# Gated linear attention, delta-rule and sparse-attention hybrid, with MLP blocks

A Trainium2 kernel in Tile, and a series of changes to it. Each change is traced through the code, then its result is given.

The kernel runs a gated linear attention layer, an MLP, a hybrid layer of sparse attention and a gated delta net, and a second MLP over 512 tokens in four tiles of 128. Weights arrive by DMA into the `ws` tag and are split into a high and a low float32r part (`wH`, `wL`, two buffers each), and `mm3` adds three TensorE products per contraction step in PSUM. In `gdn`, the eight heads go through as four pairs: `K`, `Q` and `V` project them, `solve` inverts 32-wide diagonal blocks on VectorE, and `R` inverts the rest and steps the state over four chunks. `merge` then combines the head outputs, kept in `od` except for heads 6 and 7, with the gates made from `zd` and the attention result in `ad`. Tracked reads and writes and slot releases per tag order the work across engines, and the `issue_after` edges order instructions on one engine.

## The inputs

The reference program's inputs, by name, type and shape:

~~~text
x: float32 [1, 512, 1024]
l0_norm_mix: float32 [1024]
l0_w_in: float32 [1024, 3088]
l0_w_gk_up: float32 [16, 512]
l0_b_gk: float32 [512]
l0_g_onorm: float32 [256]
l0_w_out: float32 [1024, 1024]
l0_norm_ffn: float32 [1024]
l0_w_ff1: float32 [1024, 4096]
l0_w_ff2: float32 [4096, 1024]
l1_norm_mix: float32 [1024]
l1_w_in: float32 [1024, 4112]
l1_b_f: float32 [16]
l1_g_q: float32 [64]
l1_g_k: float32 [64]
l1_w_out: float32 [1024, 1024]
l1_norm_ffn: float32 [1024]
l1_w_ff1: float32 [1024, 4096]
l1_w_ff2: float32 [4096, 1024]
final_norm: float32 [1024]
norm_mix_g_2: float32 [1, 1024]
w_in_2: float32 [1, 1024, 8280]
conv_w_2: float32 [1, 4, 3072]
a_log_2: float32 [1, 8]
dt_bias_2: float32 [1, 8]
gdn_norm_g_2: float32 [1, 128]
q_norm_g_2: float32 [1, 128]
k_norm_g_2: float32 [1, 128]
w_out_2: float32 [1, 1024, 1024]
norm_mlp_g_2: float32 [1, 1024]
w_mlp_up_2: float32 [1, 1024, 4096]
w_mlp_down_2: float32 [1, 4096, 1024]
~~~

## The kernel

This version passes the check below. Parts that the changes do not touch are left out, as marked.

~~~python
import numpy as np
from contextlib import ExitStack
import concourse.bass as bass
import concourse.tile as tile
from concourse import mybir
F32 = mybir.dt.float32
F32R = mybir.dt.float32r
BF16 = mybir.dt.bfloat16
U8 = mybir.dt.uint8
I32 = mybir.dt.int32
AF = mybir.ActivationFunctionType
OP = mybir.AluOpType
AX = mybir.AxisListType
PSUM = bass.MemoryType.PSUM
DRAM = bass.MemoryType.DRAM
S, D, F = 512, 1024, 4096
NT = S // 128
EPS = 1e-6
def wview(w, r0, nk, c0, nc_):
    return w[r0:r0 + nk * 128, c0:c0 + nc_].rearrange("(k p) c -> p k c", p=128)
class Ctx:
    def __init__(self, tc, stack, consts):
# ... lines 23 to 25 left out
        self.const = self.enter(tc.tile_pool(name="const", bufs=1))
        self.xp = self.enter(tc.tile_pool(name="xp", bufs=1))
        self.hp = self.enter(tc.tile_pool(name="hp", bufs=1))
        self.wp = self.enter(tc.tile_pool(name="wp", bufs=2))
        self.st = self.enter(tc.tile_pool(name="st", bufs=4))
        self.wk = self.enter(tc.tile_pool(name="wk", bufs=2))
        self.sm = self.enter(tc.tile_pool(name="sm", bufs=4))
        self.ps = self.enter(tc.tile_pool(name="ps", bufs=1, space=PSUM))
        self.dram = self.enter(tc.tile_pool(name="dr", bufs=1, space=DRAM))
        self.hT = (self.hp.tile([128, 8, S], F32R, name="hH"), self.hp.tile([128, 8, S], F32R, name="hL"))
        self.eps = {}
        for f in (1, 4):
            self.eps[f] = self.const.tile([128, 1], F32, name="eps%d" % f)
            nc.vector.memset(self.eps[f], f * EPS)
        nc.scalar.activation(self.const.tile([128, 1], F32, name="warm"), self.eps[1], AF.Sqrt)
        self.c, self.consts = {}, consts
    def load_consts(self, names):
        nc = self.nc
        for name in names:
            ap = self.consts[name]
            if name == "gmask":
                f = self.t2("gm")[:, 0:448]
                nc.gpsimd.dma_start(f, ap.rearrange("p l i -> p (l i)"))
                t = self.const.tile([128, 7, 64], U8, name="c_gmask")
                nc.gpsimd.tensor_copy(t.rearrange("p l i -> p (l i)"), f)
            else:
                t = self.const.tile(list(ap.shape), ap.dtype, name="c_" + name)
                nc.gpsimd.dma_start(t, ap)
            self.c[name] = t
    def psum(self, tag="pp", shape=(128, 512)):
        bufs = {"pp": 2, "pt": 2, "pa": 1, "pi": 1, "pr": 2}[tag]
        return self.ps.tile(list(shape), F32, name=tag, tag=tag, bufs=bufs)
    def gain(self, ap, n, eng=None):
        g = self.st.tile([128, n], F32, name="gain", tag="ws")
        (eng or self.nc.gpsimd).dma_start(g, bass.AP(tensor=ap.tensor, offset=ap.offset, ap=[[0, 128], [1, n]]))
        return g
    def split(self, H, L, src, eng=None):
        self.nc.scalar.activation(H, src, AF.Copy)
        if eng is None:
            self.nc.vector.tensor_sub(L, src, H.bitcast(F32))
        else:
            for k in range(src.shape[1]):
                eng.tensor_sub(L[:, k, :], src[:, k, :], H[:, k, :].bitcast(F32))
    def piece(self, w, r0, c0, n=512, eng=None):
        nc = self.nc
        H = self.wp.tile([128, 8, n], F32R, name="wH", tag="wH")
        L = self.wp.tile([128, 8, n], F32R, name="wL", tag="wL")
        for h in range(4):
            s = self.st.tile([128, 2, n], F32, name="ws", tag="ws")
            nc.sync.dma_start(s, wview(w, r0 + 256 * h, 2, c0, n))
            self.split(H[:, 2 * h:2 * h + 2, :], L[:, 2 * h:2 * h + 2, :], s, eng)
        return H, L
    def mm3(self, out, aH, aL, bH, bL, start, stop):
        m = self.nc.tensor.matmul
        m(out, aH, bH, start=start, stop=False)
        m(out, aL, bH, start=False, stop=False)
        m(out, aH, bL, start=False, stop=stop)
    def nat(self, a, W, t, ks=range(8), p=None):
        (aH, aL), (H, L) = a, W
        if p is None:
            p = self.psum("pp")
        for k in ks:
            ts = slice(t * 128, t * 128 + 128)
            self.mm3(p, aH[:, k, ts], aL[:, k, ts], H[:, k, :], L[:, k, :], k == 0, k == 7)
        return p
    def nat_steps(self, a, W, t):
        (aH, aL), (H, L) = a, W
        p = self.psum("pp")
        ts = slice(t * 128, t * 128 + 128)
        for k in range(8):
            self.mm3(p, aH[:, k, ts], aL[:, k, ts], H[:, k, :], L[:, k, :], k == 0, k == 7)
            yield p
    def tr(self, a, W, m, p=None, ts=slice(0, S)):
        (aH, aL), (H, L) = a, W
        if p is None:
            p = self.psum("pp")
        for k in range(8):
            ms = slice(m * 128, m * 128 + 128)
            self.mm3(p[:, ts], H[:, k, ms], L[:, k, ms], aH[:, k, ts], aL[:, k, ts], k == 0, k == 7)
        return p
    def rstd(self, ss, n, w=1, f=1, ins=False):
        r = self.sm.tile([128, w], F32, name="rs", tag="rs%d" % w)
        i = self.nc.scalar.activation(r, ss, AF.Sqrt, scale=float(f) / n, bias=self.eps[f])
        self.nc.vector.reciprocal(r, r)
        return (r, i.ins) if ins else r
    def rsqrt(self, x, y, t):
        v = self.nc.vector
        v.tensor_scalar(t.bitcast(I32), x.bitcast(I32), 1, None, op0=OP.logical_shift_right)
        v.tensor_scalar(y.bitcast(I32), t.bitcast(I32), -1.0, 1597463007.0, op0=OP.mult, op1=OP.add)
        for _ in range(3):
            v.tensor_mul(t, y, y)
            v.scalar_tensor_tensor(t, t, -0.5, x, op0=OP.mult, op1=OP.mult)
            v.scalar_tensor_tensor(y, t, 1.5, y, op0=OP.add, op1=OP.mult)
    def sumsq(self, src, n, ss=None):
        if ss is None:
            ss = self.sm.tile([128, 1], F32, name="ss", tag="ss")
            j = self.wk.tile([128, 1024], BF16, name="junk", tag="t2", bufs=5)
        else:
            j = self.wk.tile([128, 256], BF16, name="junk2", bufs=1)
        self.nc.scalar.activation(j[:, :n], src, AF.Square, accum_out=ss)
        return ss
    def t2(self, name):
        return self.wk.tile([128, 512], F32, name=name, tag="t2", bufs=5)
    def xtile(self, t):
        return self.xp.tile([128, D], F32, name="x%d" % t, tag="x%d" % t)
    def to_T(self, src, t, b):
        nc, dst = self.nc, self.hT
        p = self.psum("pt")
        for j in range(4):
            nc.tensor.transpose(p[:, j * 128:j * 128 + 128], src[:, j * 128:j * 128 + 128], self.c["ident"])
        ks, ts = slice(4 * b, 4 * b + 4), slice(t * 128, t * 128 + 128)
        pv = p.rearrange("p (j t) -> p j t", j=4)
        self.split(dst[0][:, ks, ts], dst[1][:, ks, ts], pv)
    def norm_T(self, x, gain, t):
        r = self.rstd(self.sumsq(x, D), D)
        xn = []
        for j in (slice(0, 512), slice(512, 1024)):
            xn.append(self.t2("xn"))
            self.nc.vector.scalar_tensor_tensor(xn[-1], x[:, j], r, gain[:, j], op0=OP.mult, op1=OP.mult)
        for b in range(2):
            self.to_T(xn[b], t, b)
def gla(C, x_in, P, done):
# ... lines 148 to 152 left out
    with tc.tile_pool(name="gla", bufs=1) as G:
        w_in = P["l0_w_in"]
        def w2k(name, tag):
            return G.tile([128, 4, 128], F32, name=name, tag=tag, bufs={"X": 4, "c2": 14}[tag])
# ... lines 157 to 165 left out
        wup = G.tile([16, 512], F32, name="wup")
        nc.gpsimd.dma_start(wup, P["l0_w_gk_up"])
        bgk = C.const.tile([128, 4], F32, name="bgk")
        nc.gpsimd.dma_start(bgk, P["l0_b_gk"].rearrange("(h p) -> p h", p=128))
        gon = G.tile([128, 256], F32, name="gon")
# ... lines 171 to 173 left out
        gs = C.st.tile([128, 8, 128], F32, name="ws", tag="ws")
        nc.sync.dma_start(gs, wview(w_in, 0, 8, 2960, 128))
        gH = C.wp.tile([128, 8, 128], F32R, name="wH", tag="wH")
        gL = C.wp.tile([128, 8, 128], F32R, name="wL", tag="wL")
# ... lines 178 to 181 left out
        glow = G.tile([16, S], F32, name="glow")
# ... lines 183 to 211 left out
        rg = G.tile([128, NT, D], F32, name="rg")
        def gate(p, j, t):
            r = rg[:, t, j * 512:j * 512 + 512]
            nc.scalar.activation(r, p, AF.Tanh, scale=0.5)
            nc.vector.scalar_tensor_tensor(r, r, 1.0, p, op0=OP.add, op1=OP.mult)
            r2 = r.rearrange("p (h v) -> p h v", h=2)
            nc.gpsimd.tensor_mul(r2, r2, gon[:, None, :].to_broadcast([128, 2, 256]))
        def steps():
            for t in range(NT):
                for p in C.nat_steps(hT, Wv, t):
                    yield
                nc.scalar.activation(v[t][:, 512:1024], p, AF.Copy)
            for j in range(2):
                W = C.piece(w_in, 0, 2048 + 512 * j, eng=nc.gpsimd)
                for t in range(NT):
                    for p in C.nat_steps(hT, W, t):
                        yield
                    gate(p, j, t)
        fill = steps()
        filled = [0]
        def filler(n):
            for _ in range(n):
                filled[0] += 1
                next(fill, None)
        acc = [w2k("acc", "c2") for h in range(4)]
        qe, kn = [], []
        eb = G.tile([128, 4, 4], F32, name="eb")
        def halves(x, l):
            return x.rearrange("p c (n o s) -> p c n o s", o=2, s=1 << l)
        def exponents(h, l):
            s = 1 << l
            bl = halves(b[h], l)
            ref = bl[:, :, :, 0, s - 1:s].to_broadcast([128, 4, 64 // s, s])
            X = w2k("X", "X")
            Xl = halves(X, l)
            nc.vector.tensor_sub(Xl[:, :, :, 0, :], ref, bl[:, :, :, 0, :])
            nc.vector.tensor_sub(Xl[:, :, :, 1, :], bl[:, :, :, 1, :], ref)
            nc.scalar.activation(X, X, AF.Exp, scale=1.0 / 16.0)
            return X
        def factors(X, h, l):
            Xl = halves(X, l)
            for o, src in ((0, k), (1, q)):
                nc.vector.tensor_mul(Xl[:, :, :, o, :], Xl[:, :, :, o, :], halves(src[h], l)[:, :, :, o, :])
# ... lines 255 to 279 left out
        def diagonal(h):
            p = C.psum("pa")
            for c in range(NT):
                nc.tensor.matmul(p[:, c * 128:c * 128 + 128], k[h][:, c, :], q[h][:, c, :], start=True, stop=True)
            nc.vector.tensor_mul(acc[h], p.rearrange("p (c i) -> p c i", c=4),
                                 C.c["ident"][:, None, :].to_broadcast([128, 4, 128]))
# ... lines 286 to 321 left out
        st = G.tile([128, 4, 256], F32, name="state")
        x1 = []
        def recur(c):
            ss = C.sm.tile([128, 4], F32, name="ss4", tag="ss4")
# ... lines 326 to 372 left out
def mlp(C, x, w1, w2, done):
    tc, nc = C.tc, C.nc
    hT = C.hT
    with tc.tile_pool(name="mlp", bufs=14) as M:
        def up(qn):
            u = []
            for j in range(2):
                W = C.piece(w1, 0, qn * 1024 + j * 512)
# ... lines 381 to 385 left out
                for m in range(4):
# ... lines 387 to 389 left out
                    H = M.tile([128, 512], F32R, name="uH")
                    L = M.tile([128, 512], F32R, name="uL")
# ... lines 392 to 397 left out
        def down(qn, u):
            for j in range(2):
                H, L = C.piece(w2, qn * 1024, j * 512)
# ... lines 401 to 414 left out
FILL = -3.4028235e38
NEG = -3.0e38
class Hybrid:
    def __init__(self, C, P, H):
# ... lines 419 to 422 left out
        def bc(name, ap, n, pool=H):
            t = pool.tile([128, n], F32, name=name)
            nc.gpsimd.dma_start(t, bass.AP(tensor=ap.tensor, offset=ap.offset, ap=[[0, 128], [1, n]]))
            return t
        self.bc = bc
        self.gg = bc("gg", P["gdn_norm_g_2"], 128)
        self.al = H.tile([128, 2], F32, name="al")
# ... lines 430 to 435 left out
        self.cw = H.tile([128, 4, 24], F32, name="cw")
        nc.vector.tensor_scalar(self.cw.rearrange("p j b -> p (j b)"), p[:, 0:96], 0.5, None, op0=OP.mult)
        self.m = [None] * NT
    def h512(self, t, w):
        return t.rearrange("p (h d) -> p h d", d=w)
    def small(self):
        C, nc, H = self.C, self.nc, self.H
        s1 = C.st.tile([128, 8, 128], F32, name="ws", tag="ws")
        nc.sync.dma_start(s1, wview(self.w, 0, 8, 6160, 128))
        s2 = C.st.tile([128, 8, 16], F32, name="ws", tag="ws")
        nc.sync.dma_start(s2, wview(self.w, 0, 8, 4096, 16))
        gH, gL = (self.A.tile([128, 8, 128], F32R, name="gw", tag="sm", bufs=2) for _ in range(2))
        for a, n, src, b in ((0, 64, s1, 0), (64, 8, s2, 0), (72, 24, s1, 72), (96, 8, s2, 8),
                             (104, 8, s1, 64), (112, 16, s1, 96)):
            C.split(gH[:, :, a:a + n], gL[:, :, a:a + n], src[:, :, b:b + n])
        p = C.tr(C.hT, (gH, gL), 0)
        self.T = self.A.tile([128, S], F32, name="T")
# ... lines 453 to 456 left out
        self.sN = self.A.tile([128, NT, 128], F32, name="sN")
        nc.vector.tensor_copy(self.sN.rearrange("p t c -> p (t c)"), p)
        self.iw = H.tile([128, NT, 8], F32, name="iw")
        nc.vector.tensor_scalar(self.iw, self.sN[:, :, 104:112], 8.0 ** -0.5 * 64.0 ** -0.5, None, op0=OP.mult)
    def decays(self):
        C, nc, H = self.C, self.nc, self.H
        T = p = self.T
        nc.scalar.activation(self.al[64:72, 0:1], self.al[64:72, 0:1], AF.Exp)
        nc.vector.tensor_scalar(self.al[64:72, 0:1], self.al[64:72, 0:1], -1.0, None, op0=OP.mult)
        mx = C.t2("mx")
        g8 = slice(64, 72)
        dt = self.al[g8, 1:2]
        nc.vector.tensor_scalar(mx[g8, :], p[g8, :], dt, 0.0, op0=OP.add, op1=OP.max)
        ln = C.t2("ln")[g8, :]
        nc.scalar.activation(ln, p[g8, :], AF.Abs, bias=dt)
        nc.scalar.activation(ln, ln, AF.Exp, scale=-1.0)
        nc.scalar.activation(ln, ln, AF.Ln, bias=1.0)
        for c in range(NT):
            cs = slice(c * 128, c * 128 + 128)
            nc.vector.tensor_tensor_scan(T[g8, cs], mx[g8, cs], ln[:, cs], 0.0, OP.add, OP.add)
        nc.vector.tensor_scalar(T[g8, :], T[g8, :], self.al[g8, 0:1], None, op0=OP.mult)
        nc.scalar.activation(T[96:104, :], p[96:104, :], AF.Tanh, scale=0.5)
        self.gcd = C.dram.tile([8, 512], F32, name="gcd")
        nc.gpsimd.dma_start(self.gcd[:, :], T[g8, :])
        gl = H.tile([128, 4], F32, name="gl")
        nc.vector.tensor_copy(gl[g8, :], T[g8, :].rearrange("p (c t) -> p c t", c=4)[:, :, 127])
        gld = C.dram.tile([1, 32], F32, name="gld")
        nc.gpsimd.dma_start(gld.rearrange("o (h c) -> (o h) c", h=8), gl[g8, :])
        glb = H.tile([128, 8, 4], F32, name="glb")
        nc.gpsimd.dma_start(glb.rearrange("p h c -> p (h c)"), gld[0:1, :].to_broadcast([128, 32]))
        p = C.psum("pt")
        for t in range(NT):
            nc.tensor.transpose(p[:, t * 128:t * 128 + 128], T[:, t * 128:t * 128 + 128], C.c["ident"])
        pv = self.h512(p, 128)
        self.gc = H.tile([128, NT, 8], F32, name="gc")
        nc.vector.tensor_copy(self.gc, pv[:, :, 64:72])
        self.beta = H.tile([128, NT, 8], F32, name="beta")
        nc.vector.tensor_scalar(self.beta, pv[:, :, 96:104], 0.5, 0.5, op0=OP.mult, op1=OP.add)
        self.egc = H.tile([128, NT, 8], F32, name="egc")
        nc.scalar.activation(self.egc, self.gc, AF.Exp)
        nc.vector.tensor_scalar(self.egc, self.egc, -1.0, None, op0=OP.mult)
        self.edl = H.tile([128, NT, 8], F32, name="edl")
        nc.vector.tensor_sub(self.edl, glb.rearrange("p h c -> p c h"), self.gc)
        nc.scalar.activation(self.edl, self.edl, AF.Exp)
        self.egl = H.tile([128, 8, 4], F32, name="egl")
        nc.scalar.activation(self.egl, glb, AF.Exp)
    def rope(self, x, cos, sin, half, eng):
        nh = x.shape[1]
        a = self.A.tile([128, 8, 2, half], F32, name="ra%d" % half, tag="ra", bufs=1)[:, 0:nh]
        b = self.A.tile([128, 8, 2, half], F32, name="rb%d" % half, tag="rb", bufs=1)[:, 0:nh]
        x2 = x[:, :, 0:2 * half].rearrange("p h (o d) -> p h o d", o=2)
        eng.tensor_mul(a, x2, cos[:, None, None, :].to_broadcast([128, nh, 2, half]))
        for o in range(2):
            eng.tensor_mul(b[:, :, o, :], x2[:, :, 1 - o, :], sin[:, o:o + 1, :].to_broadcast([128, nh, half]))
        eng.tensor_add(x2, a, b)
    def rope_i(self, x, t):
        self.rope(x, self.C.c["cosi"][:, t, :], self.C.c["sini"][:, t, :, :], 8, self.nc.vector)
    def rope_a(self, x, t):
        self.rope(x, self.C.c["cosa"][:, t, :], self.C.c["sina"][:, t, :, :], 16, self.nc.vector)
    def index_q(self, W, t):
        C, nc = self.C, self.nc
        if t == 1:
            self.iqT = self.A.tile([128, 4, S], F32, name="iqT", tag="q8", bufs=2)
        x = self.A.tile([128, 512], F32, name="nq", bufs=2)
        nc.scalar.activation(x, C.nat(C.hT, W, t), AF.Copy)
        self.rope_i(self.h512(x, 64), t)
        p = C.psum("pt")
        for j in range(4):
            nc.tensor.transpose(p[:, j * 128:j * 128 + 128], x[:, j * 128:j * 128 + 128], C.c["ident"])
        nc.scalar.activation(self.iqT[:, :, t * 128:t * 128 + 128], p.rearrange("p (j t) -> p j t", j=4), AF.Copy)
    def index_k(self):
        C, nc = self.C, self.nc
        self.ikT = self.A.tile([128, S], F32, name="ikT")
        p = C.psum("pt")
        for t in range(NT):
            x = self.A.tile([128, 2, 64], F32, name="ik", bufs=2)
            nc.vector.tensor_copy(x[:, 0, :], self.sN[:, t, 0:64])
            self.rope_i(x[:, 0:1, :], t)
            nc.vector.tensor_copy(x[:, 1, :], x[:, 0, :])
            nc.tensor.transpose(p[:, t * 128:t * 128 + 128], x.rearrange("p a d -> p (a d)"), C.c["ident"])
        nc.scalar.activation(self.ikT, p, AF.Copy)
    def score(self, t):
        C, nc = self.C, self.nc
        n = t * 128 + 128
        w = self.A.tile([128, S], F32, name="score", bufs=3)[:, 0:n]
        for h in range(8):
# ... lines 543 to 546 left out
            r = self.A.tile([128, S], F32, name="ir", bufs=2)[:, 0:n]
            nc.scalar.activation(r, p[:, 0:n], AF.Relu)
            wh = self.iw[:, t, h:h + 1]
            if h == 0:
                nc.vector.tensor_scalar(w, r, wh, None, op0=OP.mult)
            else:
                nc.vector.scalar_tensor_tensor(w, r, wh, w, op0=OP.mult, op1=OP.add)
        nc.vector.tensor_add(w[:, t * 128:], w[:, t * 128:], C.c["cmask"])
        return w
    def select(self, t, w):
        C, nc = self.C, self.nc
        n = t * 128 + 128
        for _ in range(16):
            m8 = C.sm.tile([128, 8], F32, name="m8", tag="m8")
            nc.vector.max(m8, w)
            nc.vector.match_replace(w, m8, w, FILL)
            yield
        mb = self.A.tile([128, S], BF16, name="mb", tag="mb%d" % t)[:, 0:n]
        nc.vector.tensor_scalar(mb, w, FILL, -1.0e30, op0=OP.not_equal, op1=OP.mult)
        self.mb[t] = mb
    def headnorm(self, p, nh, gain, t, out, c0):
        C, nc = self.C, self.nc
        n = nh * 128
        pv = self.h512(p[:, 0:n], 128)
        x = self.A.tile([128, 512], F32, name="nq", bufs=2)
        xv = self.h512(x[:, 0:n], 128)
        ss = C.sm.tile([128, 4], F32, name="ss4", tag="ss4")
        for h in range(nh):
            C.sumsq(pv[:, h], 128, ss[:, h:h + 1])
        r, self.sqrt = C.rstd(ss[:, 0:nh], 128, nh, ins=True)
        for h in range(nh):
            nc.vector.scalar_tensor_tensor(xv[:, h], pv[:, h], r[:, h:h + 1], gain, op0=OP.mult, op1=OP.mult)
# ... lines 579 to 584 left out
    def att_kv(self, W, t):
        C, nc = self.C, self.nc
        if t == 0:
            self.KT = self.A.tile([128, 2, S], F32, name="KT")
            self.V = self.A.tile([128, NT, 256], F32, name="V")
        p = C.nat(C.hT, W, t)
        nc.scalar.activation(self.V[:, t, :], p[:, 256:512], AF.Copy)
        self.headnorm(p, 2, self.kg, t, self.KT, 0)
    def att_q(self, W, kv, t):
        C = self.C
        if t == 0:
            self.QT[kv] = self.A.tile([128, 4, S], F32, name="QT", tag="q8", bufs=2)
        self.headnorm(C.nat(C.hT, W, t), 4, self.qg, t, self.QT[kv], 0)
    def attend(self, t, kv):
# ... lines 599 to 601 left out
        sums = C.sm.tile([128, 4], F32, name="sums", tag="sums")
        po = C.psum("pi")
        for j in range(4):
            p = C.psum("pr")
            nc.tensor.matmul(p[:, 0:n], self.QT[kv][:, j, t * 128:t * 128 + 128], self.KT[:, kv, 0:n], start=True, stop=True)
            se = self.A.tile([128, 2, S], F32, name="sm", tag="sm", bufs=2)
            s, e = se[:, 0, 0:n], se[:, 1, 0:n]
            mx = C.sm.tile([128, 1], F32, name="mx", tag="mx")
# ... lines 610 to 615 left out
            for k in range(t + 1):
                nc.tensor.matmul(po[:, j * 128:j * 128 + 128], e[:, k * 128:k * 128 + 128],
                                 self.V[:, k, kv * 128:kv * 128 + 128], start=(k == 0), stop=(k == t))
        r = C.sm.tile([128, 4], F32, name="rsum", tag="rsum")
        nc.vector.tensor_scalar(sums, sums, 2.0, None, op0=OP.mult)
        nc.vector.reciprocal(r, sums)
        ms = self.m[t][:, kv * 512:kv * 512 + 512]
        o = ms if kv else C.t2("oa")
        nc.vector.tensor_mul(self.h512(o, 128), self.h512(po, 128), r[:, :, None].to_broadcast([128, 4, 128]))
        if not kv:
            nc.vector.scalar_tensor_tensor(ms, ms, 1.0, o, op0=OP.add, op1=OP.mult)
    def gate_first(self, W, t):
        C = self.C
        self.m[t] = C.xtile(t)
        self.nc.scalar.activation(self.m[t][:, 0:512], C.nat(C.hT, W, t), AF.Copy, scale=0.5)
    def gate_second(self, W, t):
        C, nc = self.C, self.nc
        g = self.A.tile([128, 512], F32, name="nq", bufs=2)
        nc.scalar.activation(g, C.nat(C.hT, W, t), AF.Tanh, scale=0.5)
        ms = self.m[t][:, 512:1024]
        nc.vector.scalar_tensor_tensor(ms, g, 1.0, ms, op0=OP.add, op1=OP.mult)
    def conv(self, p, blk, out):
        nc = self.nc
        w = self.cw
        u = self.C.t2("u")
        nc.scalar.activation(u, p, AF.Copy)
        nc.scalar.activation(out, p, AF.Copy, scale=w[:, 3, blk:blk + 1])
        for d in (1, 2, 3):
            nc.vector.scalar_tensor_tensor(out[:, d:], u[:, 0:S - d], w[:, 3 - d, blk:blk + 1], out[:, d:],
                                           op0=OP.mult, op1=OP.add)
        nc.scalar.activation(u, out, AF.Tanh)
        nc.vector.scalar_tensor_tensor(out, u, 1.0, out, op0=OP.add, op1=OP.mult)
    def to_nat(self, xT, tag="pt"):
        p = self.C.psum(tag)
        for c in range(NT):
            cs = slice(c * 128, c * 128 + 128)
            self.nc.tensor.transpose(p[:, cs], xT[:, cs], self.C.c["ident"])
        return p
    def sq4(self, p, ss):
        for c in range(NT):
            self.C.sumsq(p[:, c * 128:c * 128 + 128], 128, ss[:, c:c + 1])
    def g2(self, name, bufs):
        return self.B.tile([128, S], F32, name=name, tag=name, bufs=bufs)
    def bcol(self, c):
        return c[:, :, None].to_broadcast([128, NT, 128])
    def gdn_decay(self, h):
        C, nc = self.C, self.nc
        gcb = C.t2("gcb")
        nc.sync.dma_start(gcb, self.gcd[h:h + 1, :].to_broadcast([128, S]))
        Dm = self.g2("qk", 4)
        for t in range(NT):
            cs = slice(t * 128, t * 128 + 128)
            nc.vector.scalar_tensor_tensor(Dm[:, cs], gcb[:, cs], self.gc[:, t, h:h + 1], C.c["dmask"],
                                           op0=OP.subtract, op1=OP.min)
        nc.scalar.activation(Dm, Dm, AF.Exp)
        qd = self.g2("qd", 4)
        nc.scalar.activation(qd, gcb, AF.Exp)
        return dict(qk=Dm, qd=qd, h=h)
    def gdn_k(self, p, hd):
        C, nc = self.C, self.nc
        h = hd["h"]
        kT = hd["kT"] = self.g2("kT", 4)
        self.conv(p, 8 + h, kT)
        pA = C.psum("pa")
        for t in range(NT):
            cs = slice(t * 128, t * 128 + 128)
            nc.tensor.matmul(pA[:, cs], kT[:, cs], kT[:, cs], start=True, stop=True)
        pn = self.to_nat(kT)
        c = hd["c"] = self.B.tile([128, 2, 4], F32, name="cc", bufs=5)
        self.sq4(pn, c[:, 0])
# ... lines 686 to 688 left out
        AT = hd["AT"] = self.AT[h // 2 % 2][:, 512 * (h % 2):512 * (h % 2) + 512]
        for t in range(NT):
            cs = slice(t * 128, t * 128 + 128)
            i = nc.vector.scalar_tensor_tensor(AT[:, cs], pA[:, cs], c[:, 1, t:t + 1], hd["qk"][:, cs],
                                               op0=OP.mult, op1=OP.mult)
        hd["AT_ins"] = i.ins
        kd = hd["kd"] = self.g2("kd", 4)
        for t in range(NT):
            cs = slice(t * 128, t * 128 + 128)
            nc.scalar.activation(kd[:, cs], pn[:, cs], AF.Copy, scale=self.edl[:, t, h:h + 1])
    def gdn_q(self, p, hd):
        C, nc = self.C, self.nc
        qT = C.t2("qT")
        self.conv(p, hd["h"], qT)
        pQ = C.psum("pa")
        for t in range(NT):
            cs = slice(t * 128, t * 128 + 128)
            nc.tensor.matmul(pQ[:, cs], hd["kT"][:, cs], qT[:, cs], start=True, stop=True)
        nc.vector.tensor_mul(hd["qk"], pQ, hd["qk"])
        nc.gpsimd.tensor_mul(hd["qd"], qT, hd["qd"])
        self.sq4(self.to_nat(qT), self.ssq[:, hd["h"]])
    def gdn_v(self, p, hd):
        C, nc = self.C, self.nc
        vT = C.t2("vT")
        self.conv(p, 16 + hd["h"], vT)
        y = C.sm.tile([128, 4], F32, name="ny", tag="ny")
        x = hd["c"][:, 0]
        C.rsqrt(x, y, C.sm.tile([128, 4], F32, name="nt", tag="nt"))
        nc.vector.tensor_mul(y, y, x)
        bv = hd["bv"] = self.g2("bv", 4)
        i = nc.vector.tensor_mul(self.h512(bv, 128), self.h512(self.to_nat(vT), 128), self.bcol(y))
        hd["bv_ins"] = i.ins
    def blocks_out(self, pair):
        C, nc = self.C, self.nc
        da = pair[0]["da"] = C.dram.tile([32, 32, 32], F32, name="da", tag="da", bufs=2)
        AT = self.AT[pair[0]["h"] // 2 % 2].rearrange("p (c t) -> p c t", c=8)
        for b in range(4):
            bs = slice(32 * b, 32 * b + 32)
            nc.sync.dma_start(da[8 * b:8 * b + 8].rearrange("c j i -> j c i"), AT[bs, :, bs])
    def blocks_in(self, pair):
        self.nc.sync.dma_start(self.blk.rearrange("p j i -> p (j i)"),
                               pair[0]["da"].rearrange("b j i -> b (j i)")[None].to_broadcast([4, 32, 1024]))
    def substitute(self, pair):
        C, nc, blk = self.C, self.nc, self.blk
        eng = nc.vector
        T, tmp, Uo = self.T3
        eng.tensor_copy(T, C.c["eye8"])
        for j in range(31):
            n = 31 - j
            eng.tensor_mul(tmp[:, 0:n], blk[:, j, j + 1:, None].to_broadcast([128, n, 8]),
                           T[:, j:j + 1, :].to_broadcast([128, n, 8]))
            eng.tensor_sub(T[:, j + 1:], T[:, j + 1:], tmp[:, 0:n])
        eng.tensor_copy(Uo, T.rearrange("p i c -> p c i"))
        du = C.dram.tile([32, 4, 8, 32], F32, name="du", tag="du", bufs=2)
        nc.sync.dma_start(du.rearrange("b o k i -> o b (k i)"), Uo.rearrange("p k i -> p (k i)"))
        U = self.U[pair[0]["h"] // 2 % len(self.U)]
        for b in range(4):
            bs = slice(32 * b, 32 * b + 32)
            nc.sync.dma_start(U[bs, :, bs], du[8 * b:8 * b + 8].rearrange("c o k i -> (o k) c i"))
        for i, hd in enumerate(pair):
            hd["U"] = U[:, 4 * i:4 * i + 4, :]
    def invert(self, hd):
        C, nc, B = self.C, self.nc, self.B
        AT = self.h512(hd["AT"], 128)
        U = hd["U"]
# ... lines 754 to 757 left out
        Tm = B.tile([128, S], F32, name="Tm", bufs=2)
        nc.scalar.activation(Tm, p, AF.Copy)
        Tm = self.h512(Tm, 128)
        m = nc.tensor.matmul
        a = [slice(32 * b, 32 * b + 32) for b in range(4)]
# ... lines 763 to 767 left out
        Q = self.Q[hd["h"] % 2]
# ... lines 769 to 784 left out
        Q = self.Q[hd["h"] % 2]
# ... lines 786 to 791 left out
    def recur(self, hd, c):
        C, nc, B = self.C, self.nc, self.B
        h = hd["h"]
        if c == 0:
            hd["st"] = B.tile([128, 128], F32, name="st", bufs=3)
            hd["o"] = self.g2("o", 2)
        st = hd["st"]
        cs = slice(c * 128, c * 128 + 128)
        p = C.psum("pr")
        if c:
            nc.tensor.matmul(p[:, 0:128], hd["kT"][:, cs], st, start=True, stop=True)
            y = B.tile([128, 128], F32, name="y", bufs=2)
            nc.vector.scalar_tensor_tensor(y, p[:, 0:128], self.egc[:, c, h:h + 1], hd["bv"][:, cs],
                                           op0=OP.mult, op1=OP.add)
        else:
            y = hd["bv"][:, cs]
        nc.tensor.matmul(p[:, 128:256], hd["U"][:, c, :], y, start=True, stop=True)
        v2 = B.tile([128, 128], F32, name="v2", bufs=2)
        nc.scalar.activation(v2, p[:, 128:256], AF.Copy, scale=hd["c"][:, 1, c:c + 1])
        if c < NT - 1:
            nc.tensor.matmul(p[:, 384:512], hd["kd"][:, cs], v2, start=True, stop=True)
        po = p[:, 256:384]
        nc.tensor.matmul(po, hd["qk"][:, cs], v2, start=True, stop=(c == 0))
        if c:
            nc.tensor.matmul(po, hd["qd"][:, cs], st, start=False, stop=True)
        if c == 0:
            nc.vector.tensor_copy(st, p[:, 384:512])
        elif c < NT - 1:
            nc.vector.scalar_tensor_tensor(st, st, self.egl[:, h, c:c + 1], p[:, 384:512],
                                           op0=OP.mult, op1=OP.add)
        C.sumsq(po, 128, self.sso[:, h, c:c + 1])
        nc.vector.tensor_mul(hd["o"][:, cs], po, self.gg)
    def zgate(self, W, j, t):
        C, nc = self.C, self.nc
        js = slice(512 * j, 512 * j + 512)
        p = C.nat(C.hT, W, t)
        Z = C.t2("Z")
        nc.scalar.activation(Z, p, AF.Tanh, scale=0.5)
        nc.vector.scalar_tensor_tensor(Z, Z, 1.0, p, op0=OP.add, op1=OP.mult)
        nc.sync.dma_start(self.zd[t][:, js], Z)
    def agate(self, W, j, t, Z=None):
        C, nc = self.C, self.nc
        js = slice(512 * j, 512 * j + 512)
        if Z is None:
            Z = C.t2("Zl")
        nc.sync.dma_start(Z, self.zd[t][:, js])
        g = C.t2("ga")
        nc.scalar.activation(g, C.nat(C.hT, W, t), AF.Tanh, scale=0.5)
        nc.vector.scalar_tensor_tensor(Z, g, 1.0, Z, op0=OP.add, op1=OP.mult)
        return Z
    def outnorm(self, j):
        C, nc = self.C, self.nc
        hs = slice(4 * j, 4 * j + 4)
        f = self.B.tile([128, 3, 4, NT], F32, name="f", bufs=2)
        x, y = f[:, 0], f[:, 1]
        nc.vector.tensor_scalar(x, self.ssq[:, hs], EPS, 128.0 * 128.0 * EPS, op0=OP.add, op1=OP.mult)
        nc.vector.tensor_add(x, x, self.sso[:, hs])
        nc.vector.tensor_scalar(x, x, 16.0 / 128.0, None, op0=OP.mult)
        C.rsqrt(x, y, f[:, 2])
        return y
    def merge(self, j, t, y, Z, last=()):
        C, nc = self.C, self.nc
        js = slice(512 * j, 512 * j + 512)
        a = C.t2("am")
        nc.sync.dma_start(a, self.ad[t][:, js])
        o = C.t2("om")
        n = 512 - 128 * len(last)
        nc.sync.dma_start(o[:, 0:n], self.od[t][:, 512 * j:512 * j + n])
        for h in range(4):
            hs = slice(h * 128, h * 128 + 128)
            src = o[:, hs] if h * 128 < n else last[h - n // 128]["o"][:, t * 128:t * 128 + 128]
            nc.vector.scalar_tensor_tensor(o[:, hs], src, y[:, h, t:t + 1], Z[:, hs], op0=OP.mult, op1=OP.mult)
        nc.vector.tensor_add(o, o, a)
        return o
    def piece2(self, c0, c1):
        C, nc = self.C, self.nc
        H = C.wp.tile([128, 8, 512], F32R, name="wH", tag="wH")
        L = C.wp.tile([128, 8, 512], F32R, name="wL", tag="wL")
        for j, c in ((0, c0), (1, c1)):
            for h in range(2):
                eng = nc.gpsimd if h == 0 else None
                s = C.st.tile([128, 4, 256], F32, name="ws", tag="ws")
                nc.sync.dma_start(s, wview(self.w, 512 * h, 4, c, 256))
                d = (slice(None), slice(4 * h, 4 * h + 4), slice(256 * j, 256 * j + 256))
                C.split(H[d], L[d], s, eng)
        return H, L
    def gdn(self):
        C, nc, hT, w = self.C, self.nc, self.C.hT, self.w
        x = [C.xtile(t) for t in range(NT)]
        self.AT = x[1:3]
        self.blk = x[3].rearrange("p (j i) -> p j i", j=32)
        self.T3 = [x[0][:, 256 * i:256 * i + 256].rearrange("p (a b) -> p a b", b=b) for i, b in enumerate((8, 8, 32))]
        self.Q = [x[0][:, 768:1024].rearrange("p (a b) -> p a b", b=64), self.B.tile([128, 4, 64], F32, name="Q")]
        self.od = C.dram.tile([NT, 128, D], F32, name="od")
        self.ssq = self.H.tile([128, 8, 4], F32, name="ssq")
        self.sso = self.H.tile([128, 8, 4], F32, name="sso")
        self.zd = C.dram.tile([NT, 128, D], F32, name="zd")
        self.U = [self.B.tile([128, 2 * NT, 128], F32, name="U%d" % i) for i in range(2)]
        for U in self.U:
            nc.gpsimd.memset(U, 0.0)
        cols = {"k": 1024, "q": 0, "v": 2048}
        order = ["k0", "k1", "q0", "v0", "q1", "v1", "k2", "q2", "k3", "v2", "q3", "v3"]
        Wq = {}
        def proj(s):
            i = order.index(s)
            if i % 2 == 0:
                Wq[i // 2] = self.piece2(*[cols[n[0]] + 256 * int(n[1]) for n in order[i:i + 2]])
            return (C.tr(hT, Wq[i // 2], 2 * (i % 2) + j) for j in range(2))
        hd = {}
        def pair(g):
            return hd[2 * g], hd[2 * g + 1]
        def R(g):
            for x in pair(g):
                self.invert(x)
            for c in range(NT):
                for x in pair(g):
                    self.recur(x, c)
            if g < 3:
                for x in pair(g):
                    h = x["h"]
                    nc.sync.dma_start(self.od[:, :, h * 128:h * 128 + 128].rearrange("c p d -> p c d"),
                                      self.h512(x["o"], 128))
        def K(g):
            for h in (2 * g, 2 * g + 1):
                hd[h] = self.gdn_decay(h)
            for p, x in zip(proj("k%d" % g), pair(g)):
                self.gdn_k(p, x)
            self.blocks_out(pair(g))
        def solve(g, after):
            with self.tc.issue_after(after):
                self.substitute(pair(g))
        def Q(g):
            for p, x in zip(proj("q%d" % g), pair(g)):
                self.gdn_q(p, x)
        def V(g):
            for p, x in zip(proj("v%d" % g), pair(g)):
                self.gdn_v(p, x)
        def gates(c):
            return C.piece(w, 0, c, eng=nc.gpsimd)
        def Z(j, *ts):
            for t in ts:
                self.zgate(Wz[j], j, t)
        def G(*ts):
            for t in ts:
                nc.sync.dma_start(self.zd[t][:, 0:512], self.agate(W, 0, t))
        Wz = {}
        K(0)
        self.blocks_in(pair(0))
        Wz[0] = gates(3072)
        Z(0, 0, 1)
        K(1)
        solve(0, hd[2]["AT_ins"])
        Z(0, 2, 3)
        Q(0)
        W = gates(6232)
        G(0, 1)
        V(0)
        self.blocks_in(pair(1))
        R(0)
        solve(1, hd[0]["bv_ins"])
        Q(1)
        G(2, 3)
        V(1)
        K(2)
        R(1)
        self.blocks_in(pair(2))
        solve(2, hd[5]["AT_ins"])
        Wz[1] = gates(3584)
        Z(1, 0, 1)
        Q(2)
        Z(1, 2, 3)
        K(3)
        V(2)
        self.blocks_in(pair(3))
        R(2)
        solve(3, hd[5]["bv_ins"])
        Q(3)
        V(3)
        R(3)
        W = gates(6744)
        Wo = C.piece(self.P["w_out_2"][0], 0, 0)
        y0 = self.outnorm(0)
        Zs = []
        for t in range(NT):
            Zs.append(self.agate(W, 1, t, self.g2(("kd", "bv")[t % 2], 4)))
            z = C.t2("Zm")
            nc.sync.dma_start(z, self.zd[t][:, 0:512])
            C.to_T(self.merge(0, t, y0, z), t, 0)
        y1 = self.outnorm(1)
        ps = [C.psum(n) for n in ("pp", "pp", "pa", "pi")]
        for t in range(NT):
            C.nat(hT, Wo, t, range(4), ps[t])
        out = []
        for t in range(NT):
            out.append(C.xtile(t))
            nc.gpsimd.dma_start(out[t], self.xd[t])
            C.to_T(self.merge(1, t, y1, Zs[t], pair(3)), t, 1)
        for t in range(NT):
            C.nat(hT, Wo, t, range(4, 8), ps[t])
# ... lines 991 to 997 left out
    def run(self):
        C, nc, tc = self.C, self.nc, self.tc
        w, hT = self.w, C.hT
        with tc.tile_pool(name="att", bufs=1) as self.A:
# ... lines 1002 to 1004 left out
            W = C.piece(w, 0, 5648)
# ... lines 1006 to 1012 left out
            def columns(c):
                return C.piece(w, 0, c, eng=nc.gpsimd)
            sc = [None] + [self.score(t) for t in range(1, NT)]
            def rounds():
                for t in range(1, NT):
                    yield from self.select(t, sc[t])
            sel = rounds()
            def select(n):
                for _ in range(n):
                    next(sel, None)
            select(4)
            Wq, Wg = columns(4112), columns(7256)
            for q, t in ((1, 0), (1, 1), (0, 0), (1, 2), (0, 1), (1, 3), (0, 2), (0, 3)):
                if q:
                    self.att_q(Wq, 0, t)
                else:
                    self.gate_first(Wg, t)
                select(4)
            Wq, Wg = columns(4624), columns(7768)
            for t in range(NT):
                self.att_q(Wq, 1, t)
                select(4)
            with tc.issue_after(self.sqrt):
                for t in range(NT):
                    nc.scalar.activation(self.m[t][:, 0:512], self.m[t][:, 0:512], AF.Tanh)
# ... lines 1038 to 1044 left out
            self.ad = C.dram.tile([NT, 128, D], F32, name="ad")
            for t in range(NT):
                nc.sync.dma_start(self.ad[t], self.m[t])
        with tc.tile_pool(name="gdn", bufs=1) as self.B:
            return self.gdn()
        return self.o
def hybrid(C, x, P, done):
    with C.tc.tile_pool(name="hy", bufs=1) as H:
        return hybrid_in(C, x, P, H, done)
def hybrid_in(C, x, P, H, done):
    nc = C.nc
    xd = C.dram.tile([NT, 128, D], F32, name="xd")
    for t in range(NT):
        nc.gpsimd.dma_start(xd[t], x[t])
    hy = Hybrid(C, P, H)
    hy.xd, hy.done = xd, done
    return hy.run()
def rope_consts(rot):
    half = rot // 2
    inv = (500000.0 ** (-np.arange(0, rot, 2, dtype=np.float32) / np.float32(rot)).astype(np.float64)).astype(np.float32)
    ang = np.arange(S, dtype=np.float32)[:, None] * inv[None, :]
    c, s = np.cos(ang), np.sin(ang)
    c = c.reshape(NT, 128, half).transpose(1, 0, 2)
    s = np.stack([-s, s], 1).reshape(NT, 128, 2, half).transpose(1, 0, 2, 3)
    return np.ascontiguousarray(c), np.ascontiguousarray(s)
def gla_masks():
    j = np.arange(128)[:, None]
    out = np.zeros((128, 7, 64), np.float32)
    for l in range(7):
        s = 1 << l
        n, r = np.divmod(np.arange(64), s)
        out[:, l, :] = (j // (2 * s) == n[None, :]) & (j % (2 * s) < s)
    return out
# ... lines 1078 to 1090 left out
def kernel_body(tc, out, consts, P):
    nc = tc.nc
    with ExitStack() as stack:
        C = Ctx(tc, stack, consts)
        def norm_for(gain):
            g = []
            def done(x, t):
                if not g:
                    g.append(C.gain(P[gain], D))
                C.norm_T(x, g[0], t)
            return done
        x = gla(C, P["x"], P, norm_for("l0_norm_ffn"))
        fin, mix = [], []
        def after_first(t, j):
            if j == 0:
                return
            if not fin:
                fin.append(C.gain(P["final_norm"], D))
                mix.append(C.gain(P["norm_mix_g_2"], D))
            xt = x[t]
            r = C.rstd(C.sumsq(xt, D), D)
            nc.vector.scalar_tensor_tensor(xt, xt, r, fin[0], op0=OP.mult, op1=OP.mult)
            C.norm_T(xt, mix[0], t)
# ... lines 1114 to 1116 left out
        def store(t, j):
            js = slice(j * 512, j * 512 + 512)
            nc.sync.dma_start(ov[:, t, js], x[t][:, js])
        mlp(C, x, P["w_mlp_up_2"][0], P["w_mlp_down_2"][0], store)
_INS = ["x", "l0_norm_mix", "l0_w_in", "l0_w_gk_up", "l0_b_gk", "l0_g_onorm", "l0_w_out", "l0_norm_ffn",
        "l0_w_ff1", "l0_w_ff2", "final_norm", "norm_mix_g_2", "w_in_2", "conv_w_2", "a_log_2", "dt_bias_2",
        "gdn_norm_g_2", "q_norm_g_2", "k_norm_g_2", "w_out_2", "norm_mlp_g_2", "w_mlp_up_2", "w_mlp_down_2"]
def kernel(**inputs):
# ... lines 1125 to 1128 left out
    def dram(name, a):
        arrays[name] = a = np.ascontiguousarray(a)
        return nc.dram_tensor(name, a.shape, mybir.dt.from_np(a.dtype), kind="ExternalInput").ap()
    P = {n: dram(f"in_{n}_dram", inputs[n]) for n in _INS}
    consts = {n: dram(f"const_{n}", a) for n, a in host_consts().items()}
    out = nc.dram_tensor("out_0_dram", (1, S, D), F32, kind="ExternalOutput").ap()
    with tile.TileContext(nc) as tc:
        kernel_body(tc, out, consts, P)
    r = run_bass_kernel_spmd(nc, [arrays], core_ids=[0])
    return r.results[0]["out_0_dram"]
~~~

## The check

Each version is built for the chip and then run in the instruction-level simulator with its race detector on. The run must end, and the outputs must be finite and agree with the reference within bounds. A version can fail by a data race (a PSUM bank conflict among them), a semaphore race, a deadlock, NaN or inf, wrong values, a read of memory that it has not written, or a refusal by the build. The simulator fills memory that was never written with NaN and refuses most reads of bytes that still belong to an earlier tile. Tile gives a tile its slot at its first write; tiles of one tag take their slots in the order in which the code first writes them, while other ready work may be reordered; a deadlock over slots is found when the kernel is built.

## Change 1, to the kernel above

~~~diff
--- before.py
+++ after.py
@@ -704,7 +704,7 @@
         for t in range(NT):
             cs = slice(t * 128, t * 128 + 128)
             nc.tensor.matmul(pQ[:, cs], hd["kT"][:, cs], qT[:, cs], start=True, stop=True)
-        nc.vector.tensor_mul(hd["qk"], pQ, hd["qk"])
+        hd["qk_ins"] = nc.vector.tensor_mul(hd["qk"], pQ, hd["qk"]).ins
         nc.gpsimd.tensor_mul(hd["qd"], qT, hd["qd"])
         self.sq4(self.to_nat(qT), self.ssq[:, hd["h"]])
     def gdn_v(self, p, hd):
@@ -716,8 +716,7 @@
         C.rsqrt(x, y, C.sm.tile([128, 4], F32, name="nt", tag="nt"))
         nc.vector.tensor_mul(y, y, x)
         bv = hd["bv"] = self.g2("bv", 4)
-        i = nc.vector.tensor_mul(self.h512(bv, 128), self.h512(self.to_nat(vT), 128), self.bcol(y))
-        hd["bv_ins"] = i.ins
+        nc.vector.tensor_mul(self.h512(bv, 128), self.h512(self.to_nat(vT), 128), self.bcol(y))
     def blocks_out(self, pair):
         C, nc = self.C, self.nc
         da = pair[0]["da"] = C.dram.tile([32, 32, 32], F32, name="da", tag="da", bufs=2)
@@ -820,7 +819,7 @@
             nc.vector.scalar_tensor_tensor(st, st, self.egl[:, h, c:c + 1], p[:, 384:512],
                                            op0=OP.mult, op1=OP.add)
         C.sumsq(po, 128, self.sso[:, h, c:c + 1])
-        nc.vector.tensor_mul(hd["o"][:, cs], po, self.gg)
+        nc.vector.tensor_copy(hd["o"][:, cs], po)
     def zgate(self, W, j, t):
         C, nc = self.C, self.nc
         js = slice(512 * j, 512 * j + 512)
@@ -828,6 +827,8 @@
         Z = C.t2("Z")
         nc.scalar.activation(Z, p, AF.Tanh, scale=0.5)
         nc.vector.scalar_tensor_tensor(Z, Z, 1.0, p, op0=OP.add, op1=OP.mult)
+        zv = self.h512(Z, 128)
+        nc.gpsimd.tensor_mul(zv, zv, self.gg[:, None, :].to_broadcast([128, 4, 128]))
         nc.sync.dma_start(self.zd[t][:, js], Z)
     def agate(self, W, j, t, Z=None):
         C, nc = self.C, self.nc
@@ -869,11 +870,10 @@
         L = C.wp.tile([128, 8, 512], F32R, name="wL", tag="wL")
         for j, c in ((0, c0), (1, c1)):
             for h in range(2):
-                eng = nc.gpsimd if h == 0 else None
                 s = C.st.tile([128, 4, 256], F32, name="ws", tag="ws")
                 nc.sync.dma_start(s, wview(self.w, 512 * h, 4, c, 256))
                 d = (slice(None), slice(4 * h, 4 * h + 4), slice(256 * j, 256 * j + 256))
-                C.split(H[d], L[d], s, eng)
+                C.split(H[d], L[d], s, nc.gpsimd)
         return H, L
     def gdn(self):
         C, nc, hT, w = self.C, self.nc, self.C.hT, self.w
@@ -890,7 +890,7 @@
         for U in self.U:
             nc.gpsimd.memset(U, 0.0)
         cols = {"k": 1024, "q": 0, "v": 2048}
-        order = ["k0", "k1", "q0", "v0", "q1", "v1", "k2", "q2", "k3", "v2", "q3", "v3"]
+        order = ["k0", "k1", "q0", "v0", "k2", "q1", "v1", "k3", "q2", "v2", "q3", "v3"]
         Wq = {}
         def proj(s):
             i = order.index(s)
@@ -933,50 +933,52 @@
                 self.zgate(Wz[j], j, t)
         def G(*ts):
             for t in ts:
-                nc.sync.dma_start(self.zd[t][:, 0:512], self.agate(W, 0, t))
+                nc.sync.dma_start(self.zd[t][:, 0:512], self.merge(0, t, y0, self.agate(W, 0, t)))
         Wz = {}
         K(0)
         self.blocks_in(pair(0))
         Wz[0] = gates(3072)
         Z(0, 0, 1)
         K(1)
-        solve(0, hd[2]["AT_ins"])
+        solve(0, hd[3]["AT_ins"])
         Z(0, 2, 3)
         Q(0)
-        W = gates(6232)
-        G(0, 1)
+        self.blocks_in(pair(1))
         V(0)
-        self.blocks_in(pair(1))
         R(0)
-        solve(1, hd[0]["bv_ins"])
-        Q(1)
-        G(2, 3)
-        V(1)
         K(2)
-        R(1)
-        self.blocks_in(pair(2))
-        solve(2, hd[5]["AT_ins"])
+        solve(1, hd[4]["AT_ins"])
         Wz[1] = gates(3584)
         Z(1, 0, 1)
+        Q(1)
+        Z(1, 2, 3)
+        self.blocks_in(pair(2))
+        V(1)
+        R(1)
+        y0 = self.outnorm(0)
+        K(3)
+        solve(2, hd[7]["AT_ins"])
         Q(2)
-        Z(1, 2, 3)
-        K(3)
+        W = gates(6232)
+        G(0)
         V(2)
         self.blocks_in(pair(3))
+        G(1)
         R(2)
-        solve(3, hd[5]["bv_ins"])
         Q(3)
+        solve(3, hd[6]["qk_ins"])
         V(3)
-        R(3)
+        with self.tc.high_priority():
+            R(3)
+        G(2, 3)
         W = gates(6744)
         Wo = C.piece(self.P["w_out_2"][0], 0, 0)
-        y0 = self.outnorm(0)
         Zs = []
         for t in range(NT):
             Zs.append(self.agate(W, 1, t, self.g2(("kd", "bv")[t % 2], 4)))
-            z = C.t2("Zm")
-            nc.sync.dma_start(z, self.zd[t][:, 0:512])
-            C.to_T(self.merge(0, t, y0, z), t, 0)
+            om = C.t2("om")
+            nc.sync.dma_start(om, self.zd[t][:, 0:512])
+            C.to_T(om, t, 0)
         y1 = self.outnorm(1)
         ps = [C.psum(n) for n in ("pp", "pp", "pa", "pi")]
         for t in range(NT):
~~~

The change reorders the `gdn` phases and weight pieces, re-anchors each `solve`, moves the `gg` multiply from `recur` to `zgate`, merges the first half inside `G`, and runs R(3) at high priority. Two things are to be checked: whether each `issue_after` anchor can complete without the `solve` it holds back, and whether `od`, `ssq` and `sso` for heads 0–3 are complete before `G` merges them.

The anchors `hd[3]["AT_ins"]`, `hd[4]["AT_ins"]`, `hd[7]["AT_ins"]` and `hd[6]["qk_ins"]` are set in K(1), K(2), K(3) and Q(3), each traced before its `solve`. Tags `qk`, `qd` and `kT` have four buffers: heads 0–3 fill them, heads 4–5 reuse slots freed by R(0), heads 6–7 those freed by R(1). K(2) and K(3) also rewrite `AT[0]` and `AT[1]` after R(0) and R(1). R(0) reads the `U` of solve(0), R(1) that of solve(1). Q(3) needs K(3)'s `kT`, a weight slot that V(2) has freed, and `t2` slots that queue behind those of G(0) and G(1), which wait on R(0) and R(1). Each anchor therefore rests only on earlier solves.

Q(0) and Q(1) write `ssq` for heads 0–3. R(0) and R(1) write `sso` and store `od` columns 0:512. `y0 = self.outnorm(0)` is traced after R(1) and G(0) later still, so tracked dependencies make `merge` wait for all three.

`zgate` multiplies both halves of `Z` by `gg` and `recur` copies `po`, so the gain enters once. The head outputs and `sso` entries that R(3) writes at high priority are those of heads 6 and 7, which G does not read.

Verdict: it passes the check.

Result: the version passed the check.

## Change 2, on top of change 1

~~~diff
--- before.py
+++ after.py
@@ -819,7 +819,7 @@
             nc.vector.scalar_tensor_tensor(st, st, self.egl[:, h, c:c + 1], p[:, 384:512],
                                            op0=OP.mult, op1=OP.add)
         C.sumsq(po, 128, self.sso[:, h, c:c + 1])
-        nc.vector.tensor_copy(hd["o"][:, cs], po)
+        nc.vector.tensor_mul(hd["o"][:, cs], po, self.gg)
     def zgate(self, W, j, t):
         C, nc = self.C, self.nc
         js = slice(512 * j, 512 * j + 512)
~~~

In `recur`, the write of `hd["o"][:, cs]` becomes a multiply of `po` by `self.gg` in place of a copy, and `zgate` stays as it is. Two things are to be checked: whether each head's output carries the factor `gg` exactly once after `merge` combines `o` with `Z`, and whether `sso` is summed from `po` without that factor.

In the version it starts from, `zgate` runs `nc.gpsimd.tensor_mul(zv, zv, self.gg[:, None, :].to_broadcast([128, 4, 128]))` before it stores `Z` to `zd`. It is called for both halves and all four row tiles, so the gates of all eight heads carry `gg`. `agate` reads `Z` back and multiplies it by one plus a tanh, which keeps that factor. `recur` now writes `po` times `self.gg` into `hd["o"]`. `merge` multiplies `src`, taken from `od` or `last`, by `y` and by `Z[:, hs]`. Column d of every head therefore carries `gg[d]` twice.

`C.sumsq(po, 128, self.sso[:, h, c:c + 1])` reads the PSUM slice `po`, and the multiply writes `hd["o"]` and leaves `po` alone. `sso` is summed without the factor, so `outnorm` gives the right `y`, and nothing there divides the second gain away.

Before `a` is added, the delta-net term in each column is off by a factor `gg[d]`, so the projection through `Wo` gives wrong values.

Verdict: it gives wrong values.

Result: the version gave wrong values.

~~~text
output 0 (1, 512, 1024): relative error 5.869e-01 (under 2e-2 is asked for); farthest at (0, 80, 686): 520.1122436523438 for -4.8878631591796875
~~~

## Change 3, on top of change 1

~~~diff
--- before.py
+++ after.py
@@ -975,7 +975,7 @@
         Wo = C.piece(self.P["w_out_2"][0], 0, 0)
         Zs = []
         for t in range(NT):
-            Zs.append(self.agate(W, 1, t, self.g2(("kd", "bv")[t % 2], 4)))
+            Zs.append(self.agate(W, 1, t))
             om = C.t2("om")
             nc.sync.dma_start(om, self.zd[t][:, 0:512])
             C.to_T(om, t, 0)
~~~

In the last gate loop of `gdn`, `agate` now takes its `Z` from the `t2` tag under the name `Zl`, rather than from the `kd` and `bv` tags. Two things are to be checked: whether five `t2` buffers suffice for the tiles kept in `Zs` plus every `ga`, `om` and `am` needed before their release, and whether each `Zs[t]` stays intact until `merge(1, ...)` reads it.

The tag `t2` of pool `wk` has `bufs=5`. With no `Z` passed, `agate` takes `C.t2("Zl")`, so each pass of the loop first writes `Zl`, `ga` and `om` in that order. `ga` is released by the `scalar_tensor_tensor` that writes `Z`, and `om` by the transposes in `to_T`. Each `Zl` stays in `Zs` until `merge(1, t, y1, Zs[t], pair(3))`. After four passes four slots are held, and `ga` and `om` of t = 3 shared the fifth in turn.

In `merge` for t = 0 the DMA into `am` takes that fifth slot. The DMA into `om` then finds none. `am` is freed only after `nc.vector.tensor_add(o, o, a)`, which needs `om`. `Zs[0]` is freed only after the multiplies that write `om`. `Zs[1]` to `Zs[3]` wait for later merges, whose `am` and `om` queue behind this one.

Each `Zs[t]` does stay intact, since its slot is not handed on before its last reader. All five slots thus wait on `om`, and the build finds the deadlock.

Verdict: it deadlocks.

Result: the version deadlocked.

~~~text
DeadlockException: Deadlock detected!
Tile om_9991 (needed by I-9992, InstDMACopy from kernel.py::860) is waiting for a slot of tag 't2' of pool 'wk' (bufs=5); all of that tag's slots are held by Zl_9764, Zl_9803, Zl_9842, Zl_9881, am_9989.
Tile wH_10336 (needed by I-10340, InstActivation from kernel.py::63) is waiting for a slot of tag 'wH' (without tag= or offset=, a tile's tag is its name) of pool 'wp' (bufs=2); all of that tag's slots are held by wH_10111, wH_9746.
Tile ws_10350 (needed by I-10351, InstDMACopy from kernel.py::75) is waiting for a slot of tag 'ws' (without tag= or offset=, a tile's tag is its name) of pool 'st' (bufs=4); all of that tag's slots are held by gain_10155, ws_10338, ws_10342, ws_10346.
[cut]
~~~
